# A change to a kernel

A Trainium2 kernel in Tile. Each change is traced through the code before it is run; then its result is given, and at the end why.

## The inputs

From the reference program:

~~~python
D_MODEL = 1024
BATCH = 1
SEQ = 2048
DEPTH = 1
MIX_WIDTH = D_MODEL
GLA_HEADS = 4
GLA_DK = 64
GLA_DV = 128
GLA_QK = GLA_HEADS * GLA_DK
GLA_V = GLA_HEADS * GLA_DV
GLA_GATE_RANK = 16
GLA_GATE_NORM = 16.0
HGRN_HEADS = 4
HGRN_DF = 128
HGRN_DV = 128
HGRN_F = HGRN_HEADS * HGRN_DF
HGRN_V = HGRN_HEADS * HGRN_DV
D_FF = 4 * D_MODEL
CHUNK = 64
EPS = 1e-6
IN_SPLITS = (GLA_QK, GLA_QK, GLA_V, GLA_V, GLA_GATE_RANK, HGRN_F, HGRN_F, HGRN_V, HGRN_V)
IN_COLS = sum(IN_SPLITS)
kernel_name = "hybrid_gla_hgrn2_sandwich_block"
_drawn_inputs = setup_inputs
def setup_inputs(seed: int = 0) -> dict:
    key = jax.random.key(seed)
    ks = jax.random.split(key, 16)
    f32 = jnp.float32
    def nrm(k, shape, fan_in):
        return jax.random.normal(k, shape, f32) * (fan_in ** -0.5)
    def gain(k, shape):
        return 1.0 + 0.02 * jax.random.normal(k, shape, f32)
    return {
        "x": jax.random.normal(ks[0], (BATCH, SEQ, D_MODEL), f32),
        "w_in": nrm(ks[1], (DEPTH, D_MODEL, IN_COLS), D_MODEL),
        "w_gk_up": nrm(ks[2], (DEPTH, GLA_GATE_RANK, GLA_QK), GLA_GATE_RANK),
        "b_gk": 0.02 * jax.random.normal(ks[3], (DEPTH, GLA_QK), f32),
        "gla_norm_w": gain(ks[4], (DEPTH, GLA_V)),
        "hgrn_norm_w": gain(ks[5], (DEPTH, HGRN_V)),
        "hgrn_lower_bounds": 0.01 * jax.random.normal(ks[6], (DEPTH + 1, HGRN_F), f32),
        "w_out": nrm(ks[7], (DEPTH, MIX_WIDTH, D_MODEL), MIX_WIDTH),
        "pre_mix_norm": gain(ks[8], (DEPTH, D_MODEL)),
        "post_mix_norm": gain(ks[9], (DEPTH, D_MODEL)),
        "pre_mlp_norm": gain(ks[10], (DEPTH, D_MODEL)),
        "post_mlp_norm": gain(ks[11], (DEPTH, D_MODEL)),
        "w_up": nrm(ks[12], (DEPTH, D_MODEL, D_FF), D_MODEL),
        "w_down": nrm(ks[13], (DEPTH, D_FF, D_MODEL), D_FF),
    }
def setup_inputs(seed=0):
    import zlib
    import numpy as np
    out = dict(_drawn_inputs(seed))
    spreads = {}
    factors = {'b_gk': 8.0,
     'gla_norm_w': 74.749,
     'hgrn_norm_w': 70.787,
     'hgrn_lower_bounds': 56.634,
     'post_mix_norm': 10.173,
     'pre_mlp_norm': 41.018,
     'post_mlp_norm': 58.079}
    for name, (base, spread) in spreads.items():
        noise = np.random.default_rng([zlib.crc32(name.encode()), seed]).standard_normal(out[name].shape)
        drawn = base * np.exp(spread * noise) if base else spread * noise
        out[name] = __import__('jax').numpy.asarray(drawn.astype(out[name].dtype))
    for name, factor in factors.items():
        out[name] = (out[name] * factor).astype(out[name].dtype)
    return out
~~~

## The kernel

This version passes the check below. Lines that stand in the diff are not repeated here, as marked.

~~~python
from contextlib import ExitStack
import numpy as np
import concourse.bass as bass
from concourse import mybir
F32 = mybir.dt.float32
F32R = mybir.dt.float32r
I32 = mybir.dt.int32
AF = mybir.ActivationFunctionType
ALU = mybir.AluOpType
AX = mybir.AxisListType
PSUM = bass.MemoryType.PSUM
DRAM = bass.MemoryType.DRAM
P = 128
T = 2048
D = 1024
KT = D // P
FF = 4096
# ... lines 18 to 23 stand in the diff
GLA_SCALE = 1.0 / 16.0
GQ, GK, GV, GG, GLR, HQ, HF, HI, HG = 0, 256, 512, 1024, 1536, 1552, 2064, 2576, 3088
class Layer:
    def __init__(self, tc, io, consts, exact):
# ... lines 28 to 44 stand in the diff
        return hi, lo
    def mm3(self, out, a, b, i, n):
        mm = self.nc.tensor.matmul
# ... lines 48 to 258 stand in the diff
            nc.vector.tensor_max(flag, flag, f)
            nc.vector.tensor_scalar_mul(f, r[:, 0, :], -1.0)
            nc.vector.tensor_max(flag, flag, f)
            nc.vector.tensor_copy(r[:, 1, :], mid)
            nc.scalar.activation(r, r, AF.Exp, scale=scale)
            nc.vector.tensor_scalar(g, g, LIMIT / scale, -LIMIT / scale, ALU.min, ALU.max)
            e = self.ct()
            nc.scalar.activation(e, g, AF.Exp, scale=-scale)
# ... lines 267 to 329 stand in the diff
                for h in range(2):
                    rows = slice(64 * h, 64 * h + 64)
                    nc.tensor.matmul(U[rows, cols], kT[:, j * P + 64 * h:j * P + 64 * h + 64],
                                     v[:, j, h * P:(h + 1) * P], start=True, stop=True)
            else:
                nc.tensor.matmul(U[:, cols], kT[:, cols], v[:, j, i * P:(i + 1) * P], start=True, stop=True)
        S = self.S[si]
        St = self.ct()
        for j in range(NCH):
            cols = slice(j * P, (j + 1) * P)
            dst = St[:, (j + 1) * P:(j + 2) * P] if j < NCH - 1 else S
            if self.exact:
                if j == 0:
                    nc.vector.tensor_copy(St[:, cols], S)
                nc.vector.tensor_scalar_mul(dst, St[:, cols], r[:, 0, j:j + 1])
                nc.vector.tensor_add(dst, dst, U[:, cols])
            else:
                if j == 0:
                    nc.vector.tensor_scalar_mul(St[:, cols], S, r[:, 1, 0:1])
                nc.vector.tensor_add(dst, St[:, cols], U[:, cols])
                if j < NCH - 1:
                    nc.vector.tensor_scalar(dst, dst, r[:, 0, j:j + 1], r[:, 1, j + 1:j + 2], ALU.mult, ALU.mult)
                else:
# ... lines 353 to 417 stand in the diff
                st = self.ct()
                nc.scalar.activation(st, tr, AF.Copy)
                nc.sync.dma_start(
# ... lines 421 to 513 stand in the diff
    with ExitStack() as ctx:
        ent = ctx.enter_context
        cp = ent(tc.tile_pool(name="consts", bufs=1))
        dp = ent(tc.tile_pool(name="scratch", bufs=1, space=DRAM))
        c = {}
        def load(key, shape, dt=F32):
            c[key] = cp.tile(shape, dt, name=f"c_{key}")
            nc.sync.dma_start(c[key], io[key])
        def const(key, shape, val):
# ... lines 523 to 530 stand in the diff
        const("flag_b", [P, NCH], 0.0)
        const("fmin", [P, 1], 1.0)
# ... lines 533 to 540 stand in the diff
            nc.vector.tensor_scalar(w[:, NCH:2 * NCH], c["flag_b"], LIMIT, None, ALU.is_le)
            nc.vector.tensor_scalar(w[:, 2 * NCH:], c["fmin"], 2.0 ** -60, None, ALU.is_ge)
            cnt = cp.tile([P, 1], F32, name="fl_cnt")
            nc.vector.tensor_reduce(cnt, w, AX.X, ALU.add)
            tot = fps.tile([1, 1], F32, name="fl_tot")
            nc.tensor.matmul(tot, c["ones"][:, 0:1], cnt, start=True, stop=True)
            toti = cp.tile([1, 1], I32, name="fl_int")
            nc.vector.tensor_copy(toti, tot)
            good = P * (2 * NCH + 1)
# ... lines 550 to 557 stand in the diff
    out = {}
    x = a["x"].reshape(T, D)
    out["x"] = x
    out["xT"] = np.ascontiguousarray(x.T)
    out["w_in"] = a["w_in"][0]
    out["w_gk_up"] = a["w_gk_up"][0]
    out["b_gk"] = np.ascontiguousarray(a["b_gk"].reshape(2, P).T)
    out["norm_w"] = np.ascontiguousarray(
        np.concatenate([a["gla_norm_w"][0], a["hgrn_norm_w"][0]]).reshape(8, P).T)
    out["hgrn_lower_bounds"] = np.ascontiguousarray(a["hgrn_lower_bounds"].reshape(2, 4, P).transpose(2, 1, 0))
    out["w_out"] = a["w_out"][0]
    for k in ("pre_mix_norm", "pre_mlp_norm"):
        out[k] = np.ascontiguousarray(a[k].reshape(KT, P).T)
    for k in ("post_mix_norm", "post_mlp_norm"):
        out[k] = a[k].reshape(1, D)
# ... lines 573 to 584 stand in the diff
            m = (i // (2 * h) == j // (2 * h)) & (i % (2 * h) >= h) & (j % (2 * h) < h)
        else:
            m = i == j
        lm.append(np.tile(m.astype(np.int32), (1, NCH)))
    out["lmask"] = np.stack(lm)
    return out
def kernel(**inputs):
    import concourse.bacc as _bacc
    import concourse.tile as _tile
    from concourse.bass_utils import run_bass_kernel_spmd as _run
    nc = _bacc.Bacc("TRN2", target_bir_lowering=False, num_devices=1)
    arrays, io = {}, {}
    for name, a in _layout(inputs).items():
        arrays[f"in_{name}"] = a
        io[name] = nc.dram_tensor(f"in_{name}", a.shape, mybir.dt.from_np(a.dtype), kind="ExternalInput").ap()
    io["out"] = nc.dram_tensor("out_0", (T, D), F32, kind="ExternalOutput").ap()
    with _tile.TileContext(nc) as tc:
        build(tc, io)
    r = _run(nc, [arrays], core_ids=[0])
    return r.results[0]["out_0"].reshape(1, T, D)
~~~

## The check

Each version is built for the chip and then run in the instruction-level simulator with its race detector on. The run must end, and the outputs must be finite and agree with the reference within bounds. A version can fail by a data race, a semaphore race, a deadlock, NaN or inf, wrong values, a read of memory that it has not written, or a refusal by the build. The simulator fills memory that was never written with NaN and refuses most reads of bytes that still belong to an earlier tile. Tile gives a tile its slot at its first write; tiles of one tag take their slots in the order in which the code first writes them, while other ready work may be reordered; a deadlock over slots is found when the kernel is built.

## Change 1, to the kernel above

~~~diff
--- before.py
+++ after.py
@@ -18,6 +18,10 @@
 TB = 512
 NBLK = T // TB
 NCH = TB // P
+TM = 1024
+GF = 2
+NG = FF // P // GF
+WM = 528
 EPS = 1e-6
 LIMIT = 64.0
 LEVELS = (64, 32, 16, 8, 4, 2, 1, 0)
@@ -28,17 +32,40 @@
         self.tc, self.nc, self.io, self.c, self.exact = tc, tc.nc, io, consts, exact
         self.tag = "x" if exact else "f"
         self.n = 0
+    def run(self, h1d, h2d):
+        tc = self.tc
+        with ExitStack() as ctx:
+            self.sb = ctx.enter_context(tc.tile_pool(name=f"sb{self.tag}", bufs=1))
+            self.ps = ctx.enter_context(tc.tile_pool(name=f"ps{self.tag}", bufs=1, space=PSUM))
+            self.mixer(h1d, h2d)
+            self.mlp(h1d, h2d)
     def name(self, s):
         self.n += 1
         return f"{s}_{self.tag}{self.n}"
-    def t(self, pool, shape, tag, dt=F32, bufs=None):
-        kw = {} if bufs is None else {"bufs": bufs}
-        return pool.tile(shape, dt, tag=tag, name=self.name(tag), **kw)
-    def split(self, hi, lo, raw, gain=None):
-        nc = self.nc
+    SLOTS = {"act": 32, "ws": 4, "wsr": 2, "wm": 16, "wmr": 2, "wide": 8, "ct": 15, "half": 2}
+    def t(self, shape, tag, dt=F32, bufs=None):
+        n = self.SLOTS[tag] if bufs is None else bufs
+        if self.exact and tag in ("ct", "wmr"):
+            n -= 1
+        return self.sb.tile(shape, dt, tag=tag, name=self.name(tag), bufs=n)
+    def ct(self):
+        return self.t([P, TB], "ct")
+    def aslot(self):
+        return self.t([P, TB], "act", F32R)
+    def zp(self):
+        return self.ps.tile([P, TB], F32, tag="zp", name=self.name("zp"), bufs=4)
+    def at(self):
+        return self.ps.tile([P, TB], F32, tag="at", name=self.name("at"), bufs=4)
+    def static(self, key, shape):
+        tl = self.sb.tile(shape, F32, name=self.name(key), bufs=1)
+        self.nc.sync.dma_start(tl, self.io[key])
+        return tl
+    def split(self, hi, lo, raw, gain=None, eng=None):
+        nc = self.nc
+        eng = nc.vector if eng is None else eng
         if gain is None:
             nc.scalar.activation(hi, raw, AF.Copy)
-            nc.vector.tensor_sub(lo, raw, hi.bitcast(F32))
+            eng.tensor_sub(lo, raw, hi.bitcast(F32))
         else:
             nc.scalar.activation(hi, raw, AF.Copy, scale=gain)
             nc.vector.scalar_tensor_tensor(lo, raw, gain, hi.bitcast(F32), ALU.mult, ALU.subtract)
@@ -48,211 +75,208 @@
         mm(out, a[0], b[0], start=i == 0, stop=False)
         mm(out, a[0], b[1], start=False, stop=False)
         mm(out, a[1], b[0], start=False, stop=i == n - 1)
-    def rstd(self, pool, ss, width, n):
-        nc = self.nc
-        ms = self.t(pool, [P, n], "ms", bufs=4)
+    def rstd(self, ss, width, n):
+        nc = self.nc
+        ms = self.t([P, n], "ms", bufs=4)
         nc.vector.tensor_scalar(ms, ss, 1.0 / width, EPS, ALU.mult, ALU.add)
-        r = self.t(pool, [P, n], "rs", bufs=4)
+        r = self.t([P, n], "rs", bufs=8)
         nc.gpsimd.tensor_tensor(r, ms, self.c["neghalf"][:, :n], ALU.pow)
         return r
-    def sigmoid(self, out, e):
-        nc = self.nc
-        nc.vector.tensor_scalar_add(e, e, 1.0)
-        nc.vector.reciprocal(out, e)
+    def sigmoid(self, out, z):
+        nc = self.nc
+        nc.scalar.activation(out, z, AF.Exp, scale=-1.0)
+        nc.scalar.activation(out, out, AF.Ln, bias=1.0)
+        nc.scalar.activation(out, out, AF.Exp, scale=-1.0)
     def mixer(self, h1d, h2d):
-        tc, nc, io, c = self.tc, self.nc, self.io, self.c
-        with ExitStack() as ctx:
-            ent = ctx.enter_context
-            self.act = ent(tc.tile_pool(name=f"act{self.tag}", bufs=1))
-            self.wp = ent(tc.tile_pool(name=f"wp{self.tag}", bufs=1))
-            self.tp = ent(tc.tile_pool(name=f"tp{self.tag}", bufs=1))
-            self.sp = ent(tc.tile_pool(name=f"sp{self.tag}", bufs=1))
-            self.ps = ent(tc.tile_pool(name=f"ps{self.tag}", bufs=1, space=PSUM))
-            self.setup_mixer()
-            hn = self.prepare(0)
-            for b in range(NBLK):
-                self.hn, self.oT = hn, []
-                for u in range(4):
-                    self.unit(u)
-                if b + 1 < NBLK:
-                    hn = self.prepare(b + 1)
-                self.out_proj(b * TB, h1d, h2d)
+        r = self.stats(0)
+        self.setup_mixer()
+        hn = self.prepare(0, r)
+        for b in range(NBLK):
+            self.hn, self.oT = hn, {}
+            for u in (0, 2, 3, 1):
+                self.unit(u)
+                if u == 3 and b + 1 < NBLK:
+                    r = self.stats(b + 1)
+            if b + 1 < NBLK:
+                hn = self.prepare(b + 1, r)
+            self.out_proj(b * TB, h1d, h2d)
     def setup_mixer(self):
-        nc, sp, io = self.nc, self.sp, self.io
-        def load(key, shape):
-            tl = sp.tile(shape, F32, name=self.name(key))
-            nc.sync.dma_start(tl, io[key])
-            return tl
-        self.pre_mix = load("pre_mix_norm", [P, KT])
-        self.normw = load("norm_w", [P, 8])
-        self.b_gk = load("b_gk", [P, 2])
-        self.wgk = load("w_gk_up", [16, 256])
-        lbr = load("hgrn_lower_bounds", [P, 4, 2])
-        self.post_mix = sp.tile([P, D], F32, name=self.name("post_mix"))
-        nc.sync.dma_start(self.post_mix, io["post_mix_norm"].broadcast_to([P, D]))
-        mx = sp.tile([P, 4], F32, name=self.name("lbm"))
+        nc, sb = self.nc, self.sb
+        self.pre_mix = self.static("pre_mix_norm", [P, KT])
+        self.normw = self.static("norm_w", [P, 8])
+        self.b_gk = self.static("b_gk", [P, 2])
+        wgk = self.t([P, TB], "ct")[:16, :256]
+        nc.sync.dma_start(wgk, self.io["w_gk_up"])
+        hi, lo = (sb.tile([16, 256], F32R, name=self.name("wgk"), bufs=1) for _ in range(2))
+        self.wgk = self.split(hi, lo, wgk)
+        lbr = self.static("hgrn_lower_bounds", [P, 4, 2])
+        self.post = self.t([P, D], "post", bufs=1)
+        nc.sync.dma_start(self.post, self.io["post_mix_norm"].broadcast_to([P, D]))
+        def small(key, shape=(P, 4)):
+            return sb.tile(list(shape), F32, name=self.name(key), bufs=1)
+        mx, e, den, self.lb, self.oml = small("lbm"), small("lbe", (P, 4, 2)), small("lbd"), small("lb"), small("oml")
         nc.vector.tensor_max(mx, lbr[:, :, 0], lbr[:, :, 1])
-        e = sp.tile([P, 4, 2], F32, name=self.name("lbe"))
         for r in range(2):
             nc.vector.tensor_sub(e[:, :, r], lbr[:, :, r], mx)
         nc.scalar.activation(e, e, AF.Exp)
-        den = sp.tile([P, 4], F32, name=self.name("lbd"))
         nc.vector.tensor_add(den, e[:, :, 0], e[:, :, 1])
         nc.vector.reciprocal(den, den)
-        self.lb = sp.tile([P, 4], F32, name=self.name("lb"))
         nc.vector.tensor_mul(self.lb, e[:, :, 0], den)
-        self.oml = sp.tile([P, 4], F32, name=self.name("oml"))
         nc.vector.tensor_scalar(self.oml, self.lb, -1.0, 1.0, ALU.mult, ALU.add)
-        self.S = []
+        self.S, self.PT, self.npt = [], [], 0
         for i in range(6):
-            s = sp.tile([P, P], F32, name=self.name("S"))
-            nc.vector.memset(s, 0.0)
-            self.S.append(s)
-        self.PT = []
+            self.S.append(small("S", (P, P)))
+            nc.vector.memset(self.S[-1], 0.0)
         for i in range(2):
-            s = sp.tile([P, TB], F32, name=self.name("PT"))
-            nc.vector.memset(s, 0.0)
-            self.PT.append(s)
-        self.npt = 0
-    def prepare(self, b):
-        nc, io, c, tp = self.nc, self.io, self.c, self.tp
-        t0 = b * TB
-        rb = self.t(self.ps, [P, TB], "zp", bufs=4)
+            self.PT.append(small("PT", (P, TB)))
+            nc.vector.memset(self.PT[-1], 0.0)
+    def stats(self, b):
+        nc = self.nc
+        out = []
         for t in range(NCH):
-            x = self.t(tp, [P, D], "wide", bufs=5)
-            nc.sync.dma_start(x, io["x"][t0 + t * P:t0 + (t + 1) * P, :])
-            ss = self.t(tp, [P, 1], "ss", bufs=6)
+            x = self.t([P, D], "wide")
+            nc.sync.dma_start(x, self.io["x"][b * TB + t * P:b * TB + (t + 1) * P, :])
+            ss = self.t([P, 1], "ss", bufs=6)
             nc.scalar.activation(x, x, AF.Square, accum_out=ss)
-            r = self.rstd(tp, ss, D, 1)
-            dg = self.t(tp, [P, P], "dg", bufs=2)
-            nc.vector.tensor_scalar_mul(dg, c["ident"], r)
+            out.append(self.rstd(ss, D, 1))
+        return out
+    def prepare(self, b, r):
+        nc, io, c = self.nc, self.io, self.c
+        rb = self.zp()
+        for t in range(NCH):
+            dg = self.t([P, P], "dg", bufs=2)
+            nc.vector.tensor_scalar_mul(dg, c["ident"], r[t])
             nc.tensor.matmul(rb[:, t * P:(t + 1) * P], c["ones"], dg, start=True, stop=True)
         hn = []
         for k in range(KT):
-            xt = self.ct()
-            nc.sync.dma_start(xt, io["xT"][k * P:(k + 1) * P, t0:t0 + TB])
+            xt = self.t([P, TB], "act")
+            nc.sync.dma_start(xt, io["xT"][k * P:(k + 1) * P, b * TB:(b + 1) * TB])
             nc.vector.scalar_tensor_tensor(xt, xt, self.pre_mix[:, k:k + 1], rb, ALU.mult, ALU.mult)
             hn.append(self.split(self.aslot(), self.aslot(), xt))
         return hn
-    def wstat(self, col, width=P):
-        nc = self.nc
-        raw = self.t(self.wp, [P, KT, P], "wsr", bufs=2)[:, :, :width]
-        nc.sync.dma_start(raw, self.io["w_in"][:, col:col + width].rearrange("(k p) n -> p k n", p=P))
-        hi, lo = (self.t(self.wp, [P, KT, P], "ws", F32R, bufs=4)[:, :, :width] for _ in range(2))
+    def wstat(self, src, col):
+        raw = self.t([P, KT, P], "wsr")
+        self.nc.sync.dma_start(raw, src[:, col:col + P].rearrange("(k p) n -> p k n", p=P))
+        hi, lo = (self.t([P, KT, P], "ws", F32R) for _ in range(2))
         return self.split(hi, lo, raw)
-    def zchan(self, col, width=P):
-        hi, lo = self.wstat(col, width)
-        ps = self.t(self.ps, [P, TB], "zp", bufs=4)[:width]
+    def zchan(self, col):
+        hi, lo = self.wstat(self.io["w_in"], col)
+        ps = self.zp()
         for k in range(KT):
             self.mm3(ps, (hi[:, k, :], lo[:, k, :]), self.hn[k], k, KT)
         return ps
-    def wmov(self, src, pieces):
-        nc = self.nc
-        out = []
-        for k in range(KT):
-            raw = self.t(self.wp, [P, 512], "wmr", bufs=1 if self.exact else 2)
-            for dst, col, n in pieces:
-                nc.sync.dma_start(raw[:, dst:dst + n], src[k * P:(k + 1) * P, col:col + n])
-            hi, lo = (self.t(self.wp, [P, 512], "wm", F32R, bufs=16) for _ in range(2))
-            out.append(self.split(hi, lo, raw))
-        return out
-    def ct(self):
-        return self.t(self.tp, [P, TB], "ct", bufs=12)
-    def aslot(self):
-        return self.t(self.act, [P, TB], "act", F32R, bufs=32)
+    def wmov(self, src, k, pieces, eng=None):
+        width = sum(n for _, n in pieces)
+        raw = self.t([P, WM], "wmr")[:, :width]
+        at = 0
+        for col, n in pieces:
+            self.nc.sync.dma_start(raw[:, at:at + n], src[k * P:(k + 1) * P, col:col + n])
+            at += n
+        hi, lo = (self.t([P, WM], "wm", F32R)[:, :width] for _ in range(2))
+        return self.split(hi, lo, raw, eng=eng)
     def unit(self, u):
-        nc, io, c, tp, exact = self.nc, self.io, self.c, self.tp, self.exact
-        gla = u < 2
-        p = u % 2
+        gla, p = u < 2, u % 2
         if u == 0:
-            gl = self.zchan(GLR, 16)
-            self.glr = self.t(tp, [16, TB], "glr", bufs=2)
-            nc.scalar.activation(self.glr, gl, AF.Copy)
-        tiles = []
-        if gla:
-            y = self.t(self.ps, [P, TB], "zp", bufs=4)
-            nc.tensor.matmul(y, self.wgk[:, p * P:(p + 1) * P], self.glr, start=True, stop=True)
-            bias = self.b_gk[:, p:p + 1]
-            e = self.ct()
-            g = self.ct()
-            nc.scalar.activation(e, y, AF.Abs, bias=bias)
-            nc.vector.tensor_scalar(g, y, bias, 0.0, ALU.add, ALU.min)
-            nc.scalar.activation(e, e, AF.Exp, scale=-1.0)
-            nc.scalar.activation(e, e, AF.Ln, bias=1.0)
-            nc.vector.tensor_sub(g, g, e)
-            qz = self.zchan(GQ + p * P)
-            q = self.ct()
-            nc.scalar.activation(q, qz, AF.Copy, scale=0.125)
-            kz = self.zchan(GK + p * P)
-            k = self.ct()
-            nc.scalar.activation(k, kz, AF.Copy)
-            tiles.append(self.decays(q, k, g, GLA_SCALE, p))
+            v, sg = self.values(u)
+            tiles = [self.gla_tile(p)]
         else:
-            for i in range(2):
-                h = 2 * p + i
-                fz = self.zchan(HF + h * P)
-                e = self.ct()
-                g = self.ct()
-                k = self.ct()
-                nc.scalar.activation(e, fz, AF.Exp, scale=-1.0)
-                self.sigmoid(e, e)
-                nc.vector.tensor_scalar(k, e, self.oml[:, h:h + 1], self.lb[:, h:h + 1], ALU.mult, ALU.add)
-                self.log_decay(g, k)
-                nc.vector.tensor_scalar(k, k, -1.0, 1.0, ALU.mult, ALU.add)
-                qz = self.zchan(HQ + h * P)
-                e = self.ct()
-                nc.scalar.activation(e, qz, AF.Exp, scale=-1.0)
-                self.sigmoid(e, e)
-                q = self.ct()
-                nc.vector.tensor_mul(q, qz, e)
-                tiles.append(self.decays(q, k, g, 1.0, 2 + h))
-        vc, gc = (GV, GG) if gla else (HI, HG)
-        w = self.wmov(io["w_in"], ((0, vc + p * 256, 256), (256, gc + p * 256, 256)))
-        v = self.t(tp, [P, NCH, 256], "vg", bufs=3)
-        sg = self.t(tp, [P, NCH, 256], "vg", bufs=3)
-        for t in range(NCH):
-            z = self.t(self.ps, [P, TB], "zp", bufs=4)
-            for kk in range(KT):
-                a = tuple(s[:, t * P:(t + 1) * P] for s in self.hn[kk])
-                self.mm3(z, a, w[kk], kk, KT)
-            nc.scalar.activation(v[:, t, :], z[:, :256], AF.Copy)
-            e = self.t(tp, [P, 256], "ge", bufs=2)
-            nc.scalar.activation(e, z[:, 256:], AF.Exp, scale=-1.0)
-            self.sigmoid(e, e)
-            nc.vector.tensor_mul(sg[:, t, :], z[:, 256:], e)
+            tiles = [self.gla_tile(p)] if gla else [self.hgrn_tile(2 * p + i) for i in range(2)]
+            v, sg = self.values(u)
         for i, tl in enumerate(tiles):
-            si = p if gla else 2 + 2 * p + i
-            St = self.states(tl, v, gla, i, si)
+            St = self.states(tl, v, gla, i, p if gla else 2 + 2 * p + i)
             for h in range(2) if gla else (i,):
                 rows = slice(64 * h, 64 * h + 64) if gla else slice(0, P)
                 self.head(u, h, rows, tl, St, v, sg)
+    def gla_tile(self, p):
+        nc, c = self.nc, self.c
+        y = self.zp()
+        self.mm3(y, tuple(w[:, p * P:(p + 1) * P] for w in self.wgk), self.glr, 0, 1)
+        bias = self.b_gk[:, p:p + 1]
+        e, g = self.ct(), self.ct()
+        nc.scalar.activation(e, y, AF.Abs, bias=bias)
+        nc.vector.tensor_scalar(g, y, bias, 0.0, ALU.add, ALU.min)
+        nc.scalar.activation(e, e, AF.Exp, scale=-1.0)
+        nc.scalar.activation(e, e, AF.Ln, bias=1.0)
+        nc.vector.tensor_sub(g, g, e)
+        q, k = self.ct(), self.ct()
+        nc.scalar.activation(q, self.zchan(GQ + p * P), AF.Copy, scale=0.125)
+        nc.scalar.activation(k, self.zchan(GK + p * P), AF.Copy)
+        return self.decays(q, k, g, GLA_SCALE)
+    def hgrn_tile(self, h):
+        nc = self.nc
+        fz = self.zchan(HF + h * P)
+        g, k = self.ct(), self.ct()
+        self.sigmoid(k, fz)
+        nc.vector.tensor_scalar(k, k, self.oml[:, h:h + 1], self.lb[:, h:h + 1], ALU.mult, ALU.add)
+        self.log_decay(g, k)
+        nc.vector.tensor_scalar(k, k, -1.0, 1.0, ALU.mult, ALU.add)
+        qz = self.zchan(HQ + h * P)
+        q = self.ct()
+        self.sigmoid(q, qz)
+        nc.vector.tensor_mul(q, qz, q)
+        return self.decays(q, k, g, 1.0)
+    def values(self, u):
+        nc, io, c = self.nc, self.io, self.c
+        gla, p = u < 2, u % 2
+        vc, gc = (GV, GG) if gla else (HI, HG)
+        pieces = [(vc + p * 256, 256), (gc + p * 256, 256)]
+        if u == 0:
+            pieces.insert(1, (GLR, 16))
+        w = [self.wmov(io["w_in"], k, pieces, nc.gpsimd) for k in range(KT)]
+        v = self.t([P, NCH, 256], "wide")
+        sg = self.t([P, NCH, 256], "wide")
+        if u == 0:
+            gt = self.at()
+        for t in range(NCH):
+            tok = slice(t * P, (t + 1) * P)
+            parts = ((0, 512),) if u else ((0, 272), (272, 528))
+            zs = []
+            for lo, hi in parts:
+                z = self.zp()[:, :hi - lo]
+                for k in range(KT):
+                    self.mm3(z, tuple(s[:, tok] for s in self.hn[k]), tuple(s[:, lo:hi] for s in w[k]), k, KT)
+                zs.append(z)
+            zv, zg = (zs[0][:, :256], zs[-1][:, -256:])
+            nc.scalar.activation(v[:, t, :], zv, AF.Copy)
+            if u == 0:
+                gl = self.t([P, 16], "gl", bufs=2)
+                nc.vector.tensor_copy(gl, zs[0][:, 256:272])
+                nc.tensor.transpose(gt[:16, tok], gl, c["ident"])
+            e = self.t([P, 256], "ge", bufs=2)
+            self.sigmoid(e, zg)
+            nc.vector.tensor_mul(sg[:, t, :], zg, e)
+        if u == 0:
+            hi, lo = (self.t([16, TB], "glr", F32R, bufs=2) for _ in range(2))
+            self.glr = self.split(hi, lo, gt[:16])
+        return v, sg
     def log_decay(self, g, f):
         nc = self.nc
         nc.scalar.activation(g, f, AF.Ln)
         if self.exact:
-            small = self.t(self.tp, [P, TB], "cti", I32, bufs=1)
+            small = self.t([P, TB], "cti", I32, bufs=1)
             nc.vector.tensor_scalar(small, f, 2.0 ** -40, None, ALU.is_lt)
             gs = self.ct()
             nc.scalar.activation(gs, f, AF.Ln, scale=2.0 ** 64)
             nc.vector.tensor_scalar_add(gs, gs, -64.0 * float(np.log(2.0)))
             nc.vector.copy_predicated(g, small, gs)
         else:
-            m = self.t(self.tp, [P, 1], "fm", bufs=4)
+            m = self.t([P, 1], "fm", bufs=4)
             nc.vector.tensor_reduce(m, f, AX.X, ALU.min)
             nc.vector.tensor_tensor(self.c["fmin"], self.c["fmin"], m, ALU.min)
-    def decays(self, q, k, g, scale, idx):
-        nc, c, tp = self.nc, self.c, self.tp
+    def decays(self, q, k, g, scale):
+        nc, c = self.nc, self.c
         b = self.ct()
-        nc.vector.tensor_tensor_scan(b, c["reset"], g, 0.0, ALU.mult, ALU.add)
+        for j in range(NCH):
+            cols = slice(j * P, (j + 1) * P)
+            nc.vector.tensor_tensor_scan(b[:, cols], c["ones"], g[:, cols], 0.0, ALU.mult, ALU.add)
         b3 = b.rearrange("p (c t) -> p c t", t=P)
-        d = g.rearrange("p (c t) -> p c t", t=P)
         last = b3[:, :, P - 1]
-        tl = {}
+        r = self.t([P, 2, NCH], "r", bufs=6)
         if not self.exact:
             mid = b3[:, :, 63]
+            d = g.rearrange("p (c t) -> p c t", t=P)
             nc.vector.tensor_sub(d, b3, b3[:, :, 63:64].broadcast_to([P, NCH, P]))
-            r = self.t(tp, [P, 2, NCH], "r", bufs=6)
-            f = self.t(tp, [P, NCH], "fl", bufs=4)
+            f = self.t([P, NCH], "fl", bufs=4)
             nc.vector.tensor_sub(r[:, 0, :], last, mid)
             flag = c["flag_a"] if scale != 1.0 else c["flag_b"]
             nc.vector.tensor_sub(f, b3[:, :, 0], mid)
@@ -267,63 +291,58 @@
             nc.vector.tensor_mul(k, k, e)
             nc.scalar.activation(g, g, AF.Exp, scale=scale)
             nc.vector.tensor_mul(q, q, g)
-            tl.update(q=q, k=k, r=r)
-        else:
-            heads = (slice(0, 64), slice(64, P)) if scale != 1.0 else (slice(0, P),)
-            pts = [self.next_pt() for _ in heads]
-            for l, h in enumerate(LEVELS):
-                mask = self.t(tp, [P, TB], "cti", I32, bufs=1)
-                nc.sync.dma_start(mask, self.io["lmask"][l])
-                if h:
-                    ql, kl = self.ct(), self.ct()
-                    bl = b.rearrange("p (n w) -> p n w", w=2 * h)
-                    nb = TB // (2 * h)
-                    q3 = ql.rearrange("p (n w) -> p n w", w=2 * h)
-                    nc.vector.tensor_sub(q3, bl, bl[:, :, h - 1:h].broadcast_to([P, nb, 2 * h]))
-                    nc.vector.tensor_scalar_max(kl, ql, 0.0)
-                    nc.vector.tensor_scalar_min(ql, ql, 0.0)
-                    nc.scalar.activation(ql, ql, AF.Exp, scale=scale)
-                    nc.scalar.activation(kl, kl, AF.Exp, scale=-scale)
-                    nc.vector.tensor_mul(ql, ql, q)
-                    nc.vector.tensor_mul(kl, kl, k)
-                else:
-                    ql, kl = q, k
-                for rows, pt in zip(heads, pts):
-                    self.scores(pt, ql, kl, rows, mask)
-            r = self.t(tp, [P, 2, NCH], "r", bufs=6)
-            nc.scalar.activation(r[:, 0, :], last, AF.Exp, scale=scale)
-            e = self.ct()
-            e3 = e.rearrange("p (c t) -> p c t", t=P)
-            nc.vector.tensor_sub(e3, b3[:, :, P - 1:P].broadcast_to([P, NCH, P]), b3)
-            nc.scalar.activation(e, e, AF.Exp, scale=scale)
-            nc.vector.tensor_mul(k, k, e)
-            nc.scalar.activation(b, b, AF.Exp, scale=scale)
-            nc.vector.tensor_mul(q, q, b)
-            tl.update(q=q, k=k, r=r, pts=pts)
-        return tl
+            return dict(q=q, k=k, r=r)
+        heads = (slice(0, 64), slice(64, P)) if scale != 1.0 else (slice(0, P),)
+        pts = [self.next_pt() for _ in heads]
+        for l, h in enumerate(LEVELS):
+            mask = self.t([P, TB], "cti", I32, bufs=1)
+            nc.sync.dma_start(mask, self.io["lmask"][l])
+            if h:
+                ql, kl = self.ct(), self.ct()
+                nb = TB // (2 * h)
+                bl, q3 = (z.rearrange("p (n w) -> p n w", w=2 * h) for z in (b, ql))
+                nc.vector.tensor_sub(q3, bl, bl[:, :, h - 1:h].broadcast_to([P, nb, 2 * h]))
+                nc.vector.tensor_scalar_max(kl, ql, 0.0)
+                nc.vector.tensor_scalar_min(ql, ql, 0.0)
+                nc.scalar.activation(ql, ql, AF.Exp, scale=scale)
+                nc.scalar.activation(kl, kl, AF.Exp, scale=-scale)
+                nc.vector.tensor_mul(ql, ql, q)
+                nc.vector.tensor_mul(kl, kl, k)
+            else:
+                ql, kl = q, k
+            for rows, pt in zip(heads, pts):
+                self.scores(pt, ql, kl, rows, mask.rearrange("p (c t) -> p c t", t=P))
+        nc.scalar.activation(r[:, 0, :], last, AF.Exp, scale=scale)
+        e = self.ct()
+        e3 = e.rearrange("p (c t) -> p c t", t=P)
+        nc.vector.tensor_sub(e3, b3[:, :, P - 1:P].broadcast_to([P, NCH, P]), b3)
+        nc.scalar.activation(e, e, AF.Exp, scale=scale)
+        nc.vector.tensor_mul(k, k, e)
+        nc.scalar.activation(b, b, AF.Exp, scale=scale)
+        nc.vector.tensor_mul(q, q, b)
+        return dict(q=q, k=k, r=r, pts=pts)
     def next_pt(self):
-        pt = self.PT[self.npt % len(self.PT)]
         self.npt += 1
-        return pt
+        return self.PT[self.npt % len(self.PT)]
     def scores(self, pt, q, k, rows, mask):
         nc = self.nc
-        sc = self.t(self.ps, [P, TB], "sc", bufs=1)
+        sc = self.at()
         for j in range(NCH):
             a, m, e = j * P, j * P + 64, (j + 1) * P
             nc.tensor.matmul(sc[0:64, a:e], k[rows, a:m], q[rows, a:e], start=True, stop=True)
             nc.tensor.matmul(sc[64:P, m:e], k[rows, m:e], q[rows, m:e], start=True, stop=True)
-        nc.vector.copy_predicated(pt[0:64], mask[0:64], sc[0:64])
-        half = [z[64:P].rearrange("p (c t) -> p c t", t=P)[:, :, 64:] for z in (pt, mask, sc)]
-        nc.vector.copy_predicated(*half)
+        pt3, sc3 = (z.rearrange("p (c t) -> p c t", t=P) for z in (pt, sc))
+        nc.vector.copy_predicated(pt3[0:64], mask[0:64], sc3[0:64])
+        nc.vector.copy_predicated(pt3[64:P, :, 64:], mask[64:P, :, 64:], sc3[64:P, :, 64:])
     def states(self, tl, v, gla, i, si):
-        nc, c, tp = self.nc, self.c, self.tp
+        nc, c = self.nc, self.c
         k, r = tl["k"], tl["r"]
-        tr = self.t(self.ps, [P, TB], "tr", bufs=1)
+        tr = self.at()
         for j in range(NCH):
             nc.tensor.transpose(tr[:, j * P:(j + 1) * P], k[:, j * P:(j + 1) * P], c["ident"])
         kT = self.ct()
         nc.scalar.activation(kT, tr, AF.Copy)
-        U = self.t(self.ps, [P, TB], "u", bufs=1)
+        U = self.at()
         for j in range(NCH):
             cols = slice(j * P, (j + 1) * P)
             if gla:
@@ -353,65 +372,66 @@
                     nc.vector.tensor_scalar_mul(dst, dst, r[:, 0, j:j + 1])
         return St
     def head(self, u, h, rows, tl, St, v, sg):
-        nc, c, tp = self.nc, self.c, self.tp
+        nc, c = self.nc, self.c
         q, k = tl["q"], tl["k"]
         if self.exact:
             pt = tl["pts"][h if len(tl["pts"]) > 1 else 0]
         else:
             pt = self.next_pt()
-            self.scores(pt, q, k, rows, c["cmask"])
-        o = self.t(self.ps, [P, TB], "o", bufs=1)
+            self.scores(pt, q, k, rows, c["cmask"].unsqueeze(1).broadcast_to([P, NCH, P]))
+        o = self.at()
         hc = slice(h * P, (h + 1) * P)
-        ss = self.t(tp, [P, NCH], "ss4", bufs=4)
+        ss = self.t([P, NCH], "ss4", bufs=4)
         for j in range(NCH):
             cols = slice(j * P, (j + 1) * P)
             nc.tensor.matmul(o[:, cols], pt[:, cols], v[:, j, hc], start=True, stop=False)
             nc.tensor.matmul(o[:, cols], q[rows, cols], St[rows, cols], start=False, stop=True)
-        sq = self.t(tp, [P, P], "sq", bufs=2)
+        sq = self.t([P, P], "sq", bufs=2)
         for j in range(NCH):
             nc.scalar.activation(sq, o[:, j * P:(j + 1) * P], AF.Square, accum_out=ss[:, j:j + 1])
-        rs = self.rstd(tp, ss, P, NCH)
+        rs = self.rstd(ss, P, NCH)
         og = self.ct()
         for j in range(NCH):
             cols = slice(j * P, (j + 1) * P)
             nc.vector.scalar_tensor_tensor(og[:, cols], o[:, cols], rs[:, j:j + 1], sg[:, j, hc],
                                            ALU.mult, ALU.mult)
-        tr = self.t(self.ps, [P, TB], "tr", bufs=1)
+        tr = self.at()
         for j in range(NCH):
             nc.tensor.transpose(tr[:, j * P:(j + 1) * P], og[:, j * P:(j + 1) * P], c["ident"])
-        self.oT.append(self.split(self.aslot(), self.aslot(), tr, self.normw[:, 2 * u + h:2 * u + h + 1]))
+        n = 2 * u + h
+        self.oT[n] = self.split(self.aslot(), self.aslot(), tr, self.normw[:, n:n + 1])
     def out_proj(self, t0, h1d, h2d):
-        nc, io, c, tp = self.nc, self.io, self.c, self.tp
-        mix = [self.t(tp, [P, D], "wide", bufs=5) for _ in range(NCH)]
-        ss = [self.t(tp, [P, 2], "ssm", bufs=8) for _ in range(NCH)]
+        nc, io, c = self.nc, self.io, self.c
+        mix = [self.t([P, D], "wide") for _ in range(NCH)]
+        ss = [self.t([P, 2], "ssm", bufs=8) for _ in range(NCH)]
         for half in range(2):
             hc = slice(half * 512, half * 512 + 512)
-            w = self.wmov(io["w_out"], ((0, half * 512, 512),))
+            order = list(self.oT)
+            w = [self.wmov(io["w_out"], k, ((half * 512, 512),), nc.gpsimd) for k in order]
             for t in range(NCH):
-                z = self.t(self.ps, [P, TB], "zp", bufs=4)
-                for k in range(KT):
-                    a = tuple(s[:, t * P:(t + 1) * P] for s in self.oT[k])
-                    self.mm3(z, a, w[k], k, KT)
+                z = self.zp()
+                for i, k in enumerate(order):
+                    self.mm3(z, tuple(s[:, t * P:(t + 1) * P] for s in self.oT[k]), w[i], i, KT)
                 nc.scalar.activation(mix[t][:, hc], z, AF.Copy)
                 junk = self.ct()
                 nc.scalar.activation(junk, z, AF.Square, accum_out=ss[t][:, half:half + 1])
         for t in range(NCH):
             tok = slice(t0 + t * P, t0 + (t + 1) * P)
-            tot = self.t(tp, [P, 1], "ss", bufs=6)
+            tot = self.t([P, 1], "ss", bufs=6)
             nc.vector.tensor_add(tot, ss[t][:, 0:1], ss[t][:, 1:2])
-            r = self.rstd(tp, tot, D, 1)
+            r = self.rstd(tot, D, 1)
             h1 = mix[t]
-            x = self.t(tp, [P, D], "wide", bufs=5)
+            x = self.t([P, D], "wide")
             nc.sync.dma_start(x, io["x"][tok, :])
-            nc.vector.scalar_tensor_tensor(h1, h1, r, self.post_mix, ALU.mult, ALU.mult)
+            nc.vector.scalar_tensor_tensor(h1, h1, r, self.post, ALU.mult, ALU.mult)
             nc.vector.tensor_add(h1, h1, x)
             nc.sync.dma_start(h1d[tok, :], h1)
-            tot = self.t(tp, [P, 1], "ss", bufs=6)
+            tot = self.t([P, 1], "ss", bufs=6)
             nc.scalar.activation(x, h1, AF.Square, accum_out=tot)
-            r = self.rstd(tp, tot, D, 1)
+            r = self.rstd(tot, D, 1)
             nc.vector.tensor_scalar_mul(x, h1, r)
             for hh in range(2):
-                tr = self.t(self.ps, [P, TB], "tr", bufs=1)
+                tr = self.at()
                 for j in range(4):
                     kk = hh * 4 + j
                     nc.tensor.transpose(tr[:, j * P:(j + 1) * P], x[:, kk * P:(kk + 1) * P], c["ident"])
@@ -421,93 +441,78 @@
                     h2d[hh * 512:hh * 512 + 512, tok].rearrange("(k p) t -> p k t", p=P),
                     st.rearrange("p (k t) -> p k t", t=P))
     def mlp(self, h1d, h2d):
-        tc, nc, io, c = self.tc, self.nc, self.io, self.c
-        TM = 1024
-        NS = TM // 512
-        NT = TM // P
-        GF = 2
-        NG = FF // P // GF
-        with ExitStack() as ctx:
-            ent = ctx.enter_context
-            mp = ent(tc.tile_pool(name=f"mp{self.tag}", bufs=1))
-            ps = ent(tc.tile_pool(name=f"mps{self.tag}", bufs=1, space=PSUM))
-            gain = mp.tile([P, KT], F32, name=self.name("pre_mlp"))
-            nc.sync.dma_start(gain, io["pre_mlp_norm"])
-            post = mp.tile([P, D], F32, name=self.name("post_mlp"))
-            nc.sync.dma_start(post, io["post_mlp_norm"].broadcast_to([P, D]))
-            def load_h2(s):
-                t0 = s * TM
-                out = []
-                for k in range(KT):
-                    row = []
-                    for m in range(NS):
-                        raw = self.t(mp, [P, 512], "tmp", bufs=6)
-                        nc.sync.dma_start(raw, h2d[k * P:(k + 1) * P, t0 + m * 512:t0 + (m + 1) * 512])
-                        hi = self.t(mp, [P, 512], "h2", F32R, bufs=2 * KT * NS)
-                        lo = self.t(mp, [P, 512], "h2", F32R, bufs=2 * KT * NS)
-                        row.append(self.split(hi, lo, raw, gain[:, k:k + 1]))
-                    out.append(row)
-                return out
-            def up(h2, g):
-                out = []
-                for f in range(g * GF, g * GF + GF):
-                    raw = self.t(mp, [P, KT, P], "wur", bufs=2)
-                    nc.sync.dma_start(raw, io["w_up"][:, f * P:(f + 1) * P].rearrange("(k p) n -> p k n", p=P))
-                    whi, wlo = (self.t(mp, [P, KT, P], "wu", F32R, bufs=4) for _ in range(2))
-                    self.split(whi, wlo, raw)
-                    row = []
-                    for m in range(NS):
-                        z = self.t(ps, [P, 512], "up", bufs=3)
-                        for k in range(KT):
-                            self.mm3(z, (whi[:, k, :], wlo[:, k, :]), h2[k][m], k, KT)
-                        r = self.t(mp, [P, 512], "tmp", bufs=6)
-                        nc.scalar.activation(r, z, AF.Relu)
-                        hi, lo = (self.t(mp, [P, 512], "u2", F32R, bufs=4 * GF * NS) for _ in range(2))
-                        nc.vector.tensor_mul(r, r, r)
-                        row.append(self.split(hi, lo, r))
-                    out.append(row)
-                return out
-            def down(acc, u2, g):
-                w = []
-                for f in range(g * GF, g * GF + GF):
-                    raw = self.t(mp, [P, D], "wdr", bufs=2)
-                    nc.sync.dma_start(raw, io["w_down"][f * P:(f + 1) * P, :])
-                    hi, lo = (self.t(mp, [P, D], "wd", F32R, bufs=6) for _ in range(2))
-                    w.append(self.split(hi, lo, raw))
-                for t in range(NT):
-                    for half in range(2):
-                        hc = slice(half * 512, half * 512 + 512)
-                        z = self.t(ps, [P, 512], "dn", bufs=5)
-                        for i in range(GF):
-                            m, tt = divmod(t, 4)
-                            a = tuple(s[:, tt * P:(tt + 1) * P] for s in u2[i][m])
-                            self.mm3(z, a, tuple(s[:, hc] for s in w[i]), i, GF)
-                        if g == 0:
-                            nc.scalar.activation(acc[t][:, hc], z, AF.Copy)
-                        else:
-                            nc.vector.tensor_add(acc[t][:, hc], acc[t][:, hc], z)
-            for s in range(T // TM):
-                h2 = load_h2(s)
-                acc = [self.t(mp, [P, D], "acc", bufs=NT) for _ in range(NT)]
-                prev = None
-                for g in range(NG):
-                    u2 = up(h2, g)
-                    if prev is not None:
-                        down(acc, prev, g - 1)
-                    prev = u2
-                down(acc, prev, NG - 1)
-                for t in range(NT):
-                    tok = slice(s * TM + t * P, s * TM + (t + 1) * P)
-                    a = acc[t]
-                    h1 = self.t(mp, [P, D], "wdr", bufs=2)
-                    nc.sync.dma_start(h1, h1d[tok, :])
-                    junk = self.t(mp, [P, D], "wdr", bufs=2)
-                    tot = self.t(mp, [P, 1], "ss", bufs=4)
-                    nc.scalar.activation(junk, a, AF.Square, accum_out=tot)
-                    r = self.rstd(mp, tot, D, 1)
-                    nc.vector.scalar_tensor_tensor(a, a, r, post, ALU.mult, ALU.mult)
-                    nc.vector.tensor_add(h1, h1, a)
-                    nc.sync.dma_start(io["out"][tok, :], h1)
+        nc, io = self.nc, self.io
+        self.pre_mlp = self.static("pre_mlp_norm", [P, KT])
+        self.post = self.t([P, D], "post", bufs=1)
+        nc.sync.dma_start(self.post, io["post_mlp_norm"].broadcast_to([P, D]))
+        for s in range(T // TM):
+            h2 = self.load_h2(s, h2d)
+            acc = [self.t([P, D], "wide") for _ in range(TM // P)]
+            u2 = [self.up(h2, f) for f in range(GF)]
+            for g in range(NG):
+                nxt = []
+                w = [self.wdown(f) for f in range(g * GF, (g + 1) * GF)]
+                for m in range(TM // 512):
+                    if g + 1 < NG:
+                        nxt.append(self.up(h2, (g + 1) * GF + m))
+                    self.down(acc, u2, w, g, m)
+                u2 = nxt
+            for t in range(TM // P):
+                self.finish(s * TM + t * P, acc[t], h1d)
+    def load_h2(self, s, h2d):
+        out = [[None] * (TM // 512) for _ in range(KT)]
+        for m in range(TM // 512):
+            for k in range(KT):
+                t0 = s * TM + m * 512
+                raw = self.t([P, 512], "act")
+                self.nc.sync.dma_start(raw, h2d[k * P:(k + 1) * P, t0:t0 + 512])
+                out[k][m] = self.split(self.aslot(), self.aslot(), raw, self.pre_mlp[:, k:k + 1])
+        return out
+    def up(self, h2, f):
+        nc = self.nc
+        hi, lo = self.wstat(self.io["w_up"], f * P)
+        row = []
+        for m in range(TM // 512):
+            z = self.zp()
+            for k in range(KT):
+                self.mm3(z, (hi[:, k, :], lo[:, k, :]), h2[k][m], k, KT)
+            r = self.ct()
+            nc.scalar.activation(r, z, AF.Relu)
+            uh, ul = (self.t([P, TB], "ct", F32R) for _ in range(2))
+            nc.vector.tensor_mul(r, r, r)
+            row.append(self.split(uh, ul, r))
+        return row
+    def wdown(self, f):
+        return [self.wmov(self.io["w_down"], f, ((half * 512, 512),)) for half in range(2)]
+    def down(self, acc, u2, w, g, m):
+        nc = self.nc
+        for tt in range(4):
+            t = 4 * m + tt
+            for half in range(2):
+                hc = slice(half * 512, half * 512 + 512)
+                z = self.at()
+                for i in range(GF):
+                    self.mm3(z, tuple(s[:, tt * P:(tt + 1) * P] for s in u2[i][m]), w[i][half], i, GF)
+                if g == 0:
+                    nc.scalar.activation(acc[t][:, hc], z, AF.Copy)
+                else:
+                    nc.vector.tensor_add(acc[t][:, hc], acc[t][:, hc], z)
+    def finish(self, t0, a, h1d):
+        nc = self.nc
+        ss = self.t([P, 2], "ssm", bufs=8)
+        for half in range(2):
+            junk = self.t([P, 512], "half")
+            nc.scalar.activation(junk, a[:, half * 512:half * 512 + 512], AF.Square, accum_out=ss[:, half:half + 1])
+        tot = self.t([P, 1], "ss", bufs=6)
+        nc.vector.tensor_add(tot, ss[:, 0:1], ss[:, 1:2])
+        r = self.rstd(tot, D, 1)
+        for half in range(2):
+            hc = slice(half * 512, half * 512 + 512)
+            h1 = self.t([P, 512], "half")
+            nc.sync.dma_start(h1, h1d[t0:t0 + P, hc])
+            nc.vector.scalar_tensor_tensor(a[:, hc], a[:, hc], r, self.post[:, hc], ALU.mult, ALU.mult)
+            nc.vector.tensor_add(a[:, hc], a[:, hc], h1)
+        nc.sync.dma_start(self.io["out"][t0:t0 + P, :], a)
 def build(tc, io, force=False):
     nc = tc.nc
     nc.scalar.preload_act_table_set("natural_log_exp_and_others")
@@ -523,8 +528,7 @@
             c[key] = cp.tile(shape, F32, name=f"c_{key}")
             nc.vector.memset(c[key], val)
         load("ident", [P, P])
-        load("reset", [P, TB])
-        load("cmask", [P, TB], I32)
+        load("cmask", [P, P], I32)
         const("ones", [P, P], 1.0)
         const("neghalf", [P, NCH], -0.5)
         const("flag_a", [P, NCH], 0.0)
@@ -533,8 +537,7 @@
         h1d = dp.tile([T, D], F32, name="h1_scratch")
         h2d = dp.tile([D, T], F32, name="h2_scratch")
         fast = Layer(tc, io, c, False)
-        fast.mixer(h1d, h2d)
-        fast.mlp(h1d, h2d)
+        fast.run(h1d, h2d)
         with tc.tile_pool(name="flagps", bufs=1, space=PSUM) as fps:
             w = cp.tile([P, 2 * NCH + 1], F32, name="fl_ok")
             nc.vector.tensor_scalar(w[:, :NCH], c["flag_a"], LIMIT / GLA_SCALE, None, ALU.is_le)
@@ -550,8 +553,7 @@
             ok = nc.values_load(toti[0:1, 0:1], min_val=0, max_val=good)
         with tc.If(ok < (good + 1 if force else good)):
             slow = Layer(tc, io, c, True)
-            slow.mixer(h1d, h2d)
-            slow.mlp(h1d, h2d)
+            slow.run(h1d, h2d)
 _OUT = "out"
 def _layout(inp):
     a = {k: np.ascontiguousarray(v) for k, v in inp.items()}
@@ -573,12 +575,9 @@
     out["w_up"] = a["w_up"][0]
     out["w_down"] = a["w_down"][0]
     out["ident"] = np.eye(P, dtype=np.float32)
-    reset = np.ones((P, TB), np.float32)
-    reset[:, ::P] = 0.0
-    out["reset"] = reset
     j = np.arange(P)[:, None]
     i = np.arange(P)[None, :]
-    out["cmask"] = np.tile((j <= i).astype(np.int32), (1, NCH))
+    out["cmask"] = (j <= i).astype(np.int32)
     lm = []
     for h in LEVELS:
         if h:
~~~

### Trace

1. The diff in order.
- Constants TM, GF, NG and WM=528 are added.
- `Layer.run` opens one SBUF pool and one PSUM pool, both shared by mixer and mlp. They replace the separate act/wp/tp/sp/ps and mp/mps pools.
- `SLOTS` fixes the counts: act 32, ws 4, wsr 2, wm 16, wmr 2, wide 8, ct 15, half 2. Exact mode takes one off ct and one off wmr.
- PSUM now has zp with 4 slots and at with 4 slots.
- `split` can run its subtraction on GpSimd. `rstd` uses 8 rs slots. `sigmoid` becomes exp, ln, exp.
- The mixer order is units 0, 2, 3, 1, and `stats` is separated from `prepare`. `xt` moves from ct to act.
- w_gk_up is staged in a ct slot and split into two F32R tiles. The 16 gate columns join the unit 0 pieces in `values`, and glr becomes an F32R pair.
- `decays` scans per chunk with `ones`. `scores` uses 3-D masks. The tr, u, o and sc tags all become at.
- `oT` is a dict keyed by head, and `out_proj` takes weights in that key order.
- The mlp is split into methods. raw h2 uses act, u2 uses ct, acc uses wide, and w_down uses wm.
- reset is dropped, and cmask shrinks to [P, P].

2. PSUM. `zp` has `bufs=4` and `at` has `bufs=4`. Each slot is 512 fp32, which is one 2 KiB bank, so eight banks are used. The flag pool opens after `fast.run` has closed its pools. PSUM fits.

3. sigmoid. With z of moderate size, exp(-z), then ln(1+.), then exp(-.) gives 1/(1+exp(-z)). The projections here have roughly unit scale, so exp does not overflow. `self.sigmoid(q, qz)` followed by `tensor_mul(q, qz, q)` still reads an intact qz. The values are sound.

4. Gate columns. For u=0 the pieces are (512,256), (1536,16), (1024,256). The raw offsets are 0, 256 and 272, for a total of 528. The parts are (0,272) and (272,528). zv is columns 0:256 of the first, gl is 256:272, and zg is the last 256 of the second. The transpose of gl [128,16] yields [16,128] at `gt[:16, tok]`. Four of these fill gt, which is then split into glr. `values(0)` precedes `gla_tile(0)`, and unit 1 comes last and reads the same glr. The contents are right.

5. Weight order. Units 0, 2, 3, 1 insert keys 0, 1, 4, 5, 6, 7, 2, 3. `order = list(self.oT)` loads w_out rows k in that same order, and `w[i]` pairs with `oT[k]`. The start and stop flags come from i. This is consistent.

6. GpSimd subtraction. In `wmov` the inputs raw and hi, and the output lo, are all in SBUF, so no PSUM operand reaches GpSimd. The glr and oT splits read PSUM, but they keep the vector engine. Legal.

7. Scan and masks. `ones` is [P, P] with value 1, and each chunk restarts from 0.0, so it equals the earlier reset scan. The broadcast cmask has shape [P, NCH, P], sliced exactly as pt3 and sc3 are. No mismatch shows.

8. act in the mixer. At `prepare(b+1)`, k=7, oT holds 16 slots and the new hn holds 14. xt is the 31st, hi the 32nd, and lo is a 33rd that needs xt alive. What frees a slot? `out_proj(b)` releases oT, and it takes no act slot (only wide, ssm, ss, wm, wmr, zp, at, ct and small tags). It may be scheduled ahead, so this spot closes without a cycle.

9. act in the mlp. `load_h2` makes 2 × 8 pairs, which is 32 tiles, and each pair also draws `raw = self.t([P, 512], "act")`. First trip: raw, hi, lo take 3 slots, then raw frees. Middle trip, m=1 k=0: 16 held plus 3. Last trip, m=1 k=7: 30 held, raw is 31, hi is 32. lo is written by `scalar_tensor_tensor(lo, raw, gain, hi...)`, which reads raw, so it needs a 33rd slot of 32.
Can an h2 tile be freed earlier? Every one is read by all 32 `up` calls.
`up` for f=0, m=1 needs that lo at k=7, so its r is never written. Later r tiles of tag ct must follow in code order, and zp has only 4 slots. No h2 tile therefore reaches its last reader. This is a cycle on every schedule, and a build-time deadlock if the build gets as far as slot scheduling.

10. ct and wide in the mlp. The old u2 takes 8 slots and the next up takes 4 plus one r, making 13 of 15. `down` for m=0 then frees 4 before the second up. acc takes 8 of 8 wide slots and mixer tiles are done by then. These would work.

11. SBUF space, since all tags now share one pool. Bytes per partition:
- act 32×2048 = 65536
- ws 4×4096 = 16384, giving 81920
- wsr 8192, giving 90112
- wm 16×2112 = 33792, giving 123904
- wmr 2×2112 = 4224, giving 128128
- wide 32768, giving 160896
- ct 15×2048 = 30720, giving 191616
- half 4096, giving 195712
- post 4096, giving 199808
- glr 2×2048 = 4096, giving 203904 (16 partitions still reserve the bytes on all 128)
- dg 1024 and sq 1024, giving 205952
- ge 2048, giving 208000
- the wgk pair 2×1024, giving 210048
- S 6×512 = 3072, giving 213120
- PT 2×2048 = 4096, giving 217216

The constants ident, cmask and ones add 1536, giving 218752. The small tags come on top, well over 1 KiB with padding.

12. The limit. The Trainium skill's SBUF page gives 224 KiB active less 16 KiB of descriptor scratch, about 208 KiB, or 212992 bytes. The sum exceeds that by 5760 before the small tiles. Does the passing code agree with 208 rather than 224? Its mixer comes to act 64, wp 60, wide 20, ct 24, glr 4, vg 12, ge 2, dg and sq 2, post 4, wgk 1, S and PT 7, which is 200 KiB. Constants add 5 KiB, and small tiles bring it to between 206 and 207 KiB. That fits under 208. Its exact mode adds 2 KiB for cti and drops one wmr buffer of 2 KiB, as a layout near 208 KiB would need. The reset and cmask savings of 3.5 KiB are already counted in the new sum. The exact layer is only 2112 bytes smaller than the fast one, so it overflows as well.

13. Weighing. Two faults look certain: the pool does not fit in SBUF, and the last lo of `load_h2` has no slot. Both belong to the build. The space excess concerns pool size, known from the traced tiles, while the slot cycle appears only as instructions are scheduled. The printed lines do not show which check the builder makes first. The forecast is a refusal for lack of space, with the act deadlock as the close alternative if the limit proves looser.

Verdict before the run: the build refuses it (chance of passing: 3 in 100).

### Result

The version was refused by the build.

~~~text
ValueError: Not enough space for pool "sbf" with 213.9375 kb per partition, max_allocated=0 in MemoryType.SB. There was 206.09375 kb per partition left
  Pool allocated at kernel.py:38
  line 601, in kernel: build(tc, io)
  line 519, in build: with ExitStack() as ctx:
~~~

## Trying a fix

Steps 11 and 12 found this: pool "sbf" is the fast layer's SBUF pool, 213.9375 kb per partition against 206.09375 left, so 7.84375 must go. Step 9 found the second fault, `raw` in `load_h2` as a 33rd `act` tile of 32. The `half` and `glr` tags cost 4 KiB each, and `ct` has room for both.

~~~diff
--- before.py
+++ after.py
@@ -43,5 +43,5 @@
         self.n += 1
         return f"{s}_{self.tag}{self.n}"
-    SLOTS = {"act": 32, "ws": 4, "wsr": 2, "wm": 16, "wmr": 2, "wide": 8, "ct": 15, "half": 2}
+    SLOTS = {"act": 32, "ws": 4, "wsr": 2, "wm": 16, "wmr": 2, "wide": 8, "ct": 15}
     def t(self, shape, tag, dt=F32, bufs=None):
         n = self.SLOTS[tag] if bufs is None else bufs
@@ -247,5 +247,5 @@
             nc.vector.tensor_mul(sg[:, t, :], zg, e)
         if u == 0:
-            hi, lo = (self.t([16, TB], "glr", F32R, bufs=2) for _ in range(2))
+            hi, lo = (self.t([P, TB], "ct", F32R)[:16] for _ in range(2))
             self.glr = self.split(hi, lo, gt[:16])
         return v, sg
@@ -465,5 +465,5 @@
             for k in range(KT):
                 t0 = s * TM + m * 512
-                raw = self.t([P, 512], "act")
+                raw = self.ct()
                 self.nc.sync.dma_start(raw, h2d[k * P:(k + 1) * P, t0:t0 + 512])
                 out[k][m] = self.split(self.aslot(), self.aslot(), raw, self.pre_mlp[:, k:k + 1])
@@ -502,5 +502,5 @@
         ss = self.t([P, 2], "ssm", bufs=8)
         for half in range(2):
-            junk = self.t([P, 512], "half")
+            junk = self.ct()
             nc.scalar.activation(junk, a[:, half * 512:half * 512 + 512], AF.Square, accum_out=ss[:, half:half + 1])
         tot = self.t([P, 1], "ss", bufs=6)
@@ -509,5 +509,5 @@
         for half in range(2):
             hc = slice(half * 512, half * 512 + 512)
-            h1 = self.t([P, 512], "half")
+            h1 = self.ct()
             nc.sync.dma_start(h1, h1d[t0:t0 + P, hc])
             nc.vector.scalar_tensor_tensor(a[:, hc], a[:, hc], r, self.post[:, hc], ALU.mult, ALU.mult)
~~~

Dropping two 4 KiB tags leaves 205.9375 kb, under 206.09375 by 160 bytes; the exact layer is smaller still. `load_h2` then holds exactly 32 `act` tiles. In `ct` the peak stays 13 of 15 in the mlp, and the glr pair adds 2 to a mixer peak near 8, with 14 slots in the exact layer. The risks are the thin space margin and the last `lo` of `prepare`, which must wait for `out_proj` to run ahead. Chance of passing: 77 in 100.

The patched version passed the check.

The run confirms that both layers fit and that the slots can be scheduled; the patched version was not run on a chip. It cures the space fault and the `load_h2` cycle for the check, though no run tested the hunks apart. It gives up the separate slots of `half` and `glr`, whose tiles now queue in `ct`'s order. Neither fault is left in a printed line; `xt` stays in `act`.

## Why change 1 failed

The rule that decides the case comes from the message: a pool must fit what the open pools leave, of the roughly 208 KiB that the Trainium skill's SBUF page calls usable. Before the change the mixer's pools were closed before `mlp` opened its own, so the two demands never added up.

The slot cycle has its own rule: a staging tile needs a slot beside every tile held to the phase's end. Separate `"tmp"` slots gave `load_h2` that.

On a chip. The build refuses this version, so no program exists and nothing reaches a chip.

The trace in hindsight. Steps 11 and 12 decided it: the 217216 bytes recount correctly, and 1856 bytes of small tiles complete the pool's demand.

One number in step 12 is false: "the exact layer is only 2112 bytes smaller than the fast one". Exact mode also never makes `"fm"` and `"fl"`, 256 bytes together, so it is 2368 smaller. At 216704 bytes it still overflows.

Step 13's doubt is settled: the refusal was for space, and the slot cycle was not reported. Step 9's cycle agrees with the code but was never run by itself; the patched version lacks it, since `raw` comes from `ct`. Step 8's closure is borne out: the patched version keeps every `xt` in `act` and was built without a deadlock.

To carry over. When phases with separate pools are merged into one, add every tag's slots and single tiles in padded bytes, small ones included, and compare with the usable SBUF less the constants. Then count separately each tag that also serves as staging for tiles held to the end of a phase.
